# A change to a kernel

A Trainium2 kernel in raw Bass. Each change is traced through the code before it is run; then its result is given, and at the end why.

## The inputs

From the reference program:

~~~python
D_MODEL = 2048
BATCH = 1
SEQ = 128
DEPTH = 1
DEC_BATCH = 1
DEC_SEQ = 512
PAST_LEN = 128
GRID_W = 64
N_MOD = 6
EPS = 1e-6
GLA_HEADS = 4
GLA_DK = D_MODEL // 16
GLA_DV = D_MODEL // 8
GLA_KW = GLA_HEADS * GLA_DK
GLA_VW = GLA_HEADS * GLA_DV
GLA_RANK = 16
GLA_TAU = 16.0
GLA_CHUNK = 64
SWA_HEADS = 16
SWA_KV_HEADS = 4
SWA_GROUP = SWA_HEADS // SWA_KV_HEADS
SWA_HEAD_DIM = 64
SWA_QW = SWA_HEADS * SWA_HEAD_DIM
SWA_KVW = SWA_KV_HEADS * SWA_HEAD_DIM
WINDOW = 128
SWA_BLOCK = 128
ROPE_BASE = 10000.0
N_EXPERTS = 16
EXPERT_FF = D_MODEL // 2
CAPACITY_FACTOR = 2
IN_WIDTHS = (GLA_KW, GLA_KW, GLA_VW, GLA_VW, GLA_RANK, GLA_RANK, SWA_QW, SWA_KVW, SWA_KVW, D_MODEL, D_MODEL)
IN_DIM = 2 * GLA_KW + 2 * GLA_VW + 2 * GLA_RANK + SWA_QW + 2 * SWA_KVW + 2 * D_MODEL
kernel_name = 'hybrid_gla_swa_ec_diffusion_step'
~~~

The reference program's inputs, by name, type and shape:

~~~text
x_prompt: float32 [1, 128, 2048]
x_sample: float32 [1, 512, 2048]
state_gla_fwd: float32 [1, 1, 4, 128, 256]
state_gla_bwd: float32 [1, 1, 4, 128, 256]
cache_k: float32 [1, 1, 128, 4, 64]
cache_v: float32 [1, 1, 128, 4, 64]
c: float32 [1, 2048]
c_ctx: float32 [2048]
w_mod: float32 [1, 2048, 12288]
b_mod: float32 [1, 12288]
g_norm1: float32 [1, 2048]
w_in: float32 [1, 2048, 8736]
w_dec_f: float32 [1, 16, 512]
b_dec_f: float32 [1, 512]
w_dec_b: float32 [1, 16, 512]
b_dec_b: float32 [1, 512]
g_gla: float32 [1, 1024]
attn_sink: float32 [1, 16]
w_branch_a: float32 [1, 1024, 2048]
w_branch_b: float32 [1, 1024, 2048]
w_out: float32 [1, 2048, 2048]
g_norm2: float32 [1, 2048]
w_router: float32 [1, 2048, 16]
w_exp_gate: float32 [1, 16, 2048, 1024]
w_exp_up: float32 [1, 16, 2048, 1024]
w_exp_down: float32 [1, 16, 1024, 2048]
g_final: float32 [2048]
~~~

## The kernel

This version passes the check below. Parts that the changes do not touch are left out, as marked.

~~~python
from contextlib import ExitStack
import numpy as np
import concourse.bass as bass
from concourse import mybir
F32 = mybir.dt.float32
F32R = mybir.dt.float32r
I32 = mybir.dt.int32
U32 = mybir.dt.uint32
ALU = mybir.AluOpType
ACT = mybir.ActivationFunctionType
AX = mybir.AxisListType
ds = bass.ds
P = 128
D = 2048
KT = D // P
LAT, CTX = 512, 128
TOK = LAT + CTX
NT = TOK // P
EPS = 1e-6
BANK = 512
GH, GK, GV, RANK = 4, 128, 256, 16
# ... lines 22 to 27 left out
NE, FF = 16, 1024
FT = FF // P
CAP_L = 2 * LAT // NE
CAP_C = 2 * CTX // NE
CAP = CAP_L + CAP_C
COL_GV = 2 * GH * GK
COL_GR = COL_GV + GH * GV
COL_GA = COL_GR + GH * GV
COL_SQ = COL_GA + 2 * RANK
COL_SKV = COL_SQ + SH * HD
COL_GATE_A = COL_SKV + 2 * SKV * HD
COL_GATE_B = COL_GATE_A + D
GA_TILES = 3
SLOTS = 4
SLOT = 2048
# ... lines 43 to 59 left out
    return 2 * m + 1
EXP_G = 3 * 8
X1_BANKS = (5, 6, 7, 2, 3, 4)
# ... lines 63 to 69 stand in the diff
GRANULES_BY = (2, 4, 4, 4)
DVE_SQUARES = (2, 4)
SP = 4
AHEAD = 3
P_A = 0
P_GATE = P_A + 9 * KT
P_OUT = P_GATE + 4 * 48
MOD_ROWS = [[r for r in range(48) if 3 + 24 * (r // 24) + r % 24 * 21 // 24 == k] for k in range(48)]
GATE_PIECES = ((0, KT), (KT, 8), (KT + 8, KT), (2 * KT + 8, 8))
P_EXP = P_OUT + 4 * KT
# ... lines 80 to 88 left out
    same = i[:, None] // CH == i[None, :] // CH
# ... lines 90 to 92 left out
    before = np.where(i[None, :] >= i[:, None], 0.0, -1e30)
    after = np.where(i[None, :] <= i[:, None], 0.0, -1e30)
# ... lines 95 to 108 left out
U_PLACE = [(5, 0, 3, 0), (6, 0, 4, 0), (5, 1, 3, 0), (6, 1, 4, 0), (5, 0, 7, 3), (6, 0, 8, 4), (5, 1, 7, 3),
# ... lines 110 to 113 left out
        self.eng, self.sem, self.base, self.n = eng, sem, 0, 0
    def step(self, ins):
        ins.then_inc(self.sem, 1)
        self.n += 1
        self.eng.wait_ge(self.sem, self.base + self.n)
# ... lines 119 to 121 left out
        self.per = per
# ... lines 123 to 126 left out
def build(nc, T):
# ... lines 128 to 132 left out
    w_eg = T["w_exp_gate"][0].rearrange("e (g p k) n -> e g p k n", p=P, k=2)
    w_eu = T["w_exp_up"][0].rearrange("e (g p k) n -> e g p k n", p=P, k=2)
    w_ed = T["w_exp_down"][0].rearrange("e (k p) n -> e p k n", p=P)
# ... lines 136 to 143 left out
    def row_bcast(row, n=P):
        return row.partition_broadcast(n)
    with ExitStack() as ctx:
        def sb(name, shape, dt=F32):
            return ctx.enter_context(nc.sbuf_tensor(name, shape, dt))
        def sem(name):
            return ctx.enter_context(nc.semaphore(name))
        ps = ctx.enter_context(nc.psum_tensor("ps", [P, 8, BANK], F32))
        cst = sb("cst", [P, C_END])
        ring = sb("ring", [P, SLOTS, SLOT])
        hT = sb("hT", [P, KT, TOK])
        ar_at = nc.sbuf_base
        ar = sb("ar", [P, 30288])
        modc = sb("modc", [P, BANK])
        cond32 = sb("cond32", [P, KT, 32])
        stat = sb("stat", [P, 2 * NT])
        decay = sb("decay", [P, 4, NCH])
        rs_gla = sb("rs_gla", [P, NT * GH])
        sink = sb("sink", [P, SH])
# ... lines 163 to 169 stand in the diff
        part = decay
        fixT = soft[:, 0, 0:2, :].rearrange("p a b -> p (a b)").rearrange("p (b c) -> p b c", c=2)
        ident = cst[:, C_ID:C_ID + P]
        def area(at, *dims):
            n = int(np.prod(dims))
            v = ar[:, at:at + n]
            if len(dims) == 2:
                v = v.rearrange("p (a b) -> p a b", a=dims[0])
            if len(dims) == 3:
                v = v.rearrange("p (a b c) -> p a b c", a=dims[0], b=dims[1])
            return v
        def split_area(name, at, *dims):
            return nc.alloc_sbuf_tensor_at(name, [P, *dims], F32R, offset=ar_at + 4 * at)
        def hT_area(at, n):
            return hT[:, :, :].rearrange("p k t -> p (k t)")[:, at:at + n]
        modrow = area(29264, 2, BANK)
        junk, junk2 = area(8 * D, D), area(10752, D)
# ... lines 187 to 241 left out
        gt2 = area(28240, D)
# ... lines 243 to 249 left out
        tkT = area(27488, 2, ROWS)
        tkD = area(27584, 2, 16)
        tkI = area(27616, 16)
        aff_sums = area(27632, NT, 16)
        flip = cst[0:CAP_L, C_FLIP:C_FLIP + CAP_L]
# ... lines 255 to 279 stand in the diff
        mr_a, mr_d, s_mT, mb_ld, rows_ld, h_m = (
            sem("mod_rows_by_act"), sem("mod_rows_by_dve"),
            sem("mod_rows_transposed_then_summed"), sem("mod_bias"), sem("rows_loaded"), sem("h_modulated"))
# ... lines 283 to 310 left out
        n2_sq, n2_h, n2_tr, n2_cp, n2_st, lg_pe = (sem("x1_squares_summed_then_rooted"), sem("xs_normed"), sem("x1_transposed"),
                                                   sem("x1T_copied"), sem("x1_scaled_stored"), sem("logits_by_chunk"))
        af_e, af_r, af_tr, af_cp, tk_d, tk_tr, tk_cp = (sem("aff_exp"), sem("aff_rows"), sem("aff_transposed"),
                                                        sem("aff_copied"), sem("topk"), sem("topk_transposed"), sem("topk_ready"))
        gi_cp, xs_ld, xs_tr = sem("gather_index"), sem("xs_then_last_rows_gathered"), sem("xs_transposed")
        hd_s, hd_r, hd_tr, hd_cp, ye_r, ye_st = (
            sem("gate_silu"), sem("hidden_then_last_rows_summed"), sem("hidden_transposed"), sem("hidden_copied_then_last_squares_summed"),
            sem("expert_out"), sem("expert_added"))
        y_ld, y_sq, y_r = [sem(f"states_then_y_loaded{t}") for t in range(NT)], sem("y_rooted"), sem("y_ready")
# ... lines 320 to 324 left out
        def gate_split(sp, n, q, lo, hi):
            first = GATE_PIECES[q][0]
            def mod_sums(k):
                dve = sp.eng
                for r in MOD_ROWS[first + k]:
                    m, kk = r // 4, r % 4
# ... lines 331 to 390 left out
        def copy_pT(act, u):
            for i, _ in enumerate(unit_keys(units[u][0])[1]):
# ... lines 393 to 396 left out
                act.activation(pT_of(u, i), ps[:, turned_bank(n), :], ACT.Copy).then_inc(pt_cp, 1)
        def copy_o(act, u):
            t, g = units[u]
            act.wait_ge(pv_pe, u + 1)
            act.activation(swT[:, 2 * g:2 * g + 2, t * P:(t + 1) * P],
# ... lines 402 to 410 stand in the diff
            else:
                eng.wait_ge(piece_used, last + (SP + 1))
        class Split:
            def __init__(self, eng, high):
                self.eng, self.high = eng, high
            def pieces(self, first, turn, granule, gturn, src, lo, hi, beside=None):
                for k in range(lo, hi):
                    s, g = (first + k) % SP, granule(k) if callable(granule) else granule + k // 4
                    raw = ring[:, g % SLOTS, :].rearrange("p (k n) -> p k n", k=4)[:, k % 4, :]
                    if self.high:
                        if k % 4 == 0:
                            self.eng.wait_ge(slot_ready[g % SLOTS], gturn * 16 + 16 * (g // SLOTS + 1))
                        self.eng.wait_ge(piece_used, turn + (first + k + 1))
                        self.eng.activation(spW[:, s, 0, :], raw, ACT.Copy)
                        self.eng.activation(spX[:, s, 0, :], (src[k] if type(src) is dict else src[:, k, :]), ACT.Copy).then_inc(piece_high, 1)
                    else:
                        self.eng.wait_ge(piece_high, turn + (first + k + 1))
# ... lines 428 to 475 left out
        def _(sync):
            def load(g, src, dst=None):
                first, turn = g
# ... lines 479 to 485 left out
            def k2(v):
                return v.rearrange("p (k n) -> p k n", k=2)
            for t in range(NT):
                sync.dma_start(xrow[:, t, :], x_of[t]).then_inc(x_ld[t], 16)
            for m in (1, 0):
                for q in range(SECTIONS):
                    for j in range(4):
                        cols = slice(m * D + q * BANK, m * D + (q + 1) * BANK)
# ... lines 494 to 504 left out
            loaded = {"W": 0, "M": 0}
            for at, (kind, i) in enumerate(CHUNK_ORDER):
                block, j = loaded[kind] // 4, loaded[kind] % 4
                loaded[kind] += 1
                col = (0, BANK, 2 * BANK, 3 * BANK, COL_GR, COL_GR + BANK, COL_SKV, COL_SQ, COL_SQ + BANK)[i]
# ... lines 510 to 513 left out
            with sync.Fori(0, 4) as n:
                for j in range(12):
                    w, at = (w_a, w_b)[j // 6], j % 6
                    if at < 4:
                        src = w_in[:, 4 * at:4 * at + 4, ds(n * BANK + (COL_GATE_A, COL_GATE_B)[j // 6], BANK)]
                    else:
                        src = w[:, 4 * (at - 4):4 * (at - 4) + 4, ds(n * BANK, BANK)]
                    load((G_GATE + gate_place(j), n * 24), src, k4)
                    cols = ds(n * BANK + 5 * D, BANK) if j >= 8 else ds(n * (2 * BANK) + (3 * D + j // 4 * BANK), BANK)
                    load((G_GATE + mod_place(j), n * 24), w_mod[:, 4 * (j % 4):4 * (j % 4) + 4, cols], k4)
# ... lines 524 to 538 stand in the diff
            sync.wait_ge(piece_used, SP + P_EXP)
            for j in range(2, 5):
                expert(0, j)
# ... lines 542 to 555 stand in the diff
            sync.wait_ge(y_sto, 16 * (NT + 2))
        @block.gpsimd
        def _(pool):
            pool.dma_start(cst[:, 0:P], T["consts"][:, 0:P]).then_inc(rows_ld, 16)
            for at, src in ((0, T["c"][0]), (KT, T["c_ctx"]), (2 * KT, T["b_mod"][0, 0:2 * D]), (4 * KT, T["g_norm1"][0])):
                rows = src.rearrange("(k p) -> k p", p=P)
                pool.dma_start(cond[at:at + rows.shape[0], :], rows).then_inc(rows_ld, 16)
            def mod_load(dst, who, part, s, n=P):
                pool.dma_start(dst, row_bcast(mod_dram[who, part * D:(part + 1) * D], n)).then_inc(s, 16)
# ... lines 565 to 567 left out
            for who in range(2):
                pool.dma_start(mod_dram[who:who + 1, 2 * D:6 * D], T["b_mod"][0:1, 2 * D:6 * D]).then_inc(mb_ld, 16)
# ... lines 570 to 585 left out
            def load_state(s):
                h, dr = s // 2, s % 2
                src = T["state_gla_bwd" if dr else "state_gla_fwd"][0, 0, h]
# ... lines 589 to 641 left out
            for half in range(4):
                cols = slice(half * BANK, (half + 1) * BANK)
# ... lines 644 to 664 left out
            def store_x1(n):
                pool.wait_ge(wo_ev, NT * (n + 1))
                cols = slice(n * BANK, (n + 1) * BANK)
                pool.dma_start(y_dram.rearrange("(t p) d -> p t d", p=P)[:, :, cols], x1[:, :, cols]).then_inc(x1_st, 16)
            def store_scaled(n):
                pool.wait_ge(x1_sc, NT * (n + 1))
                cols = slice(n * BANK, (n + 1) * BANK)
# ... lines 672 to 720 left out
            with pool.Fori(0, NE - 2) as e:
# ... lines 722 to 727 left out
                pool.tensor_copy(sidx[:, :], idxT[0:CAP, ds(e, 1)]).then_inc(pool_step, 1)
# ... lines 729 to 735 left out
            pool.wait_ge(xs_tr, NE)
# ... lines 737 to 740 left out
            pool.wait_ge(pool_step, NE)
            gather(idxT[0:CAP, NE:NE + 1])
# ... lines 743 to 749 stand in the diff
                pool.dma_start(y_of[t], yrow[t]).then_inc(y_sto, 16)
            pool.wait_ge(y_sto, 16 * NT)
            pool.wait_ge(y_r, NT + 1)
            pool.indirect_dma_start(x_out[0], bass.IndirectOffsetOnAxis(ap=sidx[0:CAP_L, :], axis=0), last_rows[0:CAP_L, :], None)\
                .then_inc(y_sto, 16)
            pool.wait_ge(y_r, NT + 2)
            pool.indirect_dma_start(x_out[1], bass.IndirectOffsetOnAxis(ap=gidx[0:CAP_C, :], axis=0), last_prompt[0:CAP_C, :],
                                    None).then_inc(y_sto, 16)
        @block.tensor
        def _(pe):
            def slot(first, turn):
                s = first % SLOTS
                pe.wait_ge(slot_ready[s], turn * 16 + 16 * (first // SLOTS + 1))
                return ring[:, s, :]
            pe.sem_inc(slot_used, SLOTS)
            pe.sem_inc(piece_used, SP)
# ... lines 766 to 1066 left out
            for u, (t, g) in enumerate(units):
                _, blocks = unit_keys(t)
                first = first_block[u]
# ... lines 1070 to 1111 left out
            def mod_sum(n, part, bank_copied=None):
# ... lines 1113 to 1116 left out
                for i in range(4):
                    cols = slice(i % 2 * 2 * P, (i % 2 + 1) * 2 * P)
# ... lines 1119 to 1163 left out
            def x1_transposes(c, t):
                i = NT * c + t
                pe.wait_ge(x1_sc, i + 1)
                bank = X1_BANKS[i % 6]
# ... lines 1168 to 1217 left out
            def turned_rows(i, v):
                pe.transpose(ps[0:CAP_L, 7, i * ROWS:(i + 1) * ROWS], v[0:ROWS, 0:CAP_L], ident[0:ROWS, 0:ROWS]).then_inc(tk_tr, 1)
            def prompt_rows(i, v):
                return pe.matmul(ps[CAP_L:CAP, 7, i * ROWS:(i + 1) * ROWS], v[0:ROWS, 0:CAP_C], ident[0:ROWS, 0:ROWS],
                                 start=True, stop=True)
            pe.wait_ge(tk_d, 1)
            turned_rows(0, vals)
            prompt_rows(0, vals)
            pe.wait_ge(tk_d, 2)
            turned_rows(1, idxf)
            pe.wait_ge(tk_d, 3)
            pe.matmul(ps[0:CAP_L, 6, 0:2 * NE], flip, tkT[0:CAP_L, :, NE:2 * NE], start=True, stop=True).then_inc(tk_tr, 1)
# ... lines 1230 to 1302 stand in the diff
            def x_copies(t):
                for q in range(4):
                    act.wait_ge(h_tr, 4 * t + q + 1)
                    act.activation(hT[:, 4 * q:4 * q + 4, t * P:(t + 1) * P],
                                   ps[:, q, :].rearrange("p (k t) -> p k t", k=4), ACT.Copy).then_inc(h_cp, 1)
# ... lines 1308 to 1315 left out
            def mod_rows(section):
                act.wait_ge(slot_used, SLOTS + 4 * section + 4)
                act.activation(modrow[:, 0, :], ps[:, 7, :], ACT.Copy).then_inc(mr_a, 1)
# ... lines 1319 to 1583 left out
            def copy_x1T(c):
                for t in range(NT):
                    i = NT * c + t
                    act.wait_ge(n2_tr, i + 2)
                    act.activation(x1T[c][:, :, t * P:(t + 1) * P],
                                   ps[:, X1_BANKS[i % 6], :].rearrange("p (k t) -> p k t", k=4), ACT.Copy).then_inc(n2_cp, 1)
# ... lines 1590 to 1592 left out
            act.wait_ge(lg_pe, 1)
            act.activation(x1T[3][:, :, TOK:TOK + 2], kept[:, :, :], ACT.Copy)
            copy_x1T(3)
            act.wait_ge(n2_sq, 1)
            act.activation(stat[:, NT:2 * NT], stat[:, 0:NT], ACT.Sqrt, scale=1.0 / D, bias=epsb[:, :]).then_inc(n2_sq, 1)
            act.wait_ge(lg_pe, 4)
            act.activation(lgT[:, LAT:TOK + 2], ps[:, 1, 0:CTX + 2], ACT.Copy).then_inc(lg_cp, 1)
            act.wait_ge(lg_pe, 5)
            act.activation(lgT[:, 0:LAT], ps[:, 0, :], ACT.Copy).then_inc(lg_cp, 1)
            act.wait_ge(af_e, 1)
# ... lines 1603 to 1673 stand in the diff
        def _(dve):
            ch = Chain(dve, dve_step)
# ... lines 1676 to 1684 left out
            dve.sem_inc(mT_free, 1)
            dve.sem_inc(ye_free, 1)
            dve.sem_inc(ye_r, 1)
# ... lines 1688 to 1819 left out
            def state_chain(s, lo, hi):
# ... lines 1821 to 1824 left out
                for u in range(lo, hi):
                    c = order[u]
                    bank, half, made, _ = U_PLACE[u]
# ... lines 1828 to 1837 left out
                    src, dst = (8, 9) if u == 1 else (u - 2, u - 1)
# ... lines 1839 to 1842 left out
            def out_copies(h):
                for i, b in enumerate((2, 1, 0)):
# ... lines 1845 to 1847 left out
                    src = ps[:, b, 0:n * GV].rearrange("p (t v) -> p t v", t=n)
# ... lines 1849 to 1983 left out
            def scale_x1(n, b):
                cols, who = slice(n * BANK, (n + 1) * BANK), b // 4
# ... lines 1986 to 2055 left out
            dve.tensor_copy(tkT[0:CAP_L], ps[0:CAP_L, 7, 0:2 * ROWS].rearrange("p (v c) -> p v c", v=2)).then_inc(tk_d, 1)
            dve.wait_ge(tk_d, 3)
            dve.wait_ge(tk_tr, 3)
            first, turned = tkT[0:CAP_L, :, 0:NE], ps[0:CAP_L, 6, 0:2 * NE].rearrange("p (v c) -> p v c", v=2)
            ch.step(dve.tensor_tensor(tkD[0:CAP_L], first, turned, ALU.subtract))
            ch.step(dve.scalar_tensor_tensor(tkI[0:CAP_L, :], tkD[0:CAP_L, 0, :], 0.0, tkD[0:CAP_L, 1, :], ALU.is_ge, ALU.mult))
            ch.step(dve.tensor_tensor(tkI[0:CAP_L, :], tkI[0:CAP_L, :], turned[:, 1, :], ALU.add))
            dve.tensor_copy(gidx[0:CAP_L, :], tkI[0:CAP_L, 0:1])
            dve.wait_ge(tk_tr, 4)
            dve.tensor_copy(gidx[CAP_L:CAP, :], ps[CAP_L:CAP, 7, 5 * NE:5 * NE + 1]).then_inc(gi_cp, 1)
            ch.step(dve.tensor_copy(tkT[CAP_L:CAP], ps[CAP_L:CAP, 7, 0:2 * ROWS].rearrange("p (v c) -> p v c", v=2)))
            dve.tensor_copy(idxT[0:CAP_L, 0:NE], tkI[0:CAP_L, 0:NE])
            dve.tensor_copy(idxT[CAP_L:CAP, 0:NE], tkT[CAP_L:CAP, 1, 2 * NE:]).then_inc(tk_cp, 1)
            ch.step(dve.tensor_scalar(tkP[0:CAP_C, :], ps[0:CAP_C, 7, 2 * ROWS + ROWS - 1:3 * ROWS], -float(LAT), None, ALU.add))
# ... lines 2070 to 2097 stand in the diff
                to = ye[0:CAP, :].rearrange("r (k m) -> r k m", k=2)[:, :, lo // 2:hi // 2]
# ... lines 2099 to 2114 stand in the diff
                r = stat[:, NT + t:NT + t + 1]
# ... lines 2116 to 2193 stand in the diff
INS = ["x_prompt", "x_sample", "state_gla_fwd", "state_gla_bwd", "cache_k", "cache_v", "c", "c_ctx", "w_mod", "b_mod",
       "g_norm1", "w_in", "w_dec_f", "b_dec_f", "w_dec_b", "b_dec_b", "g_gla", "attn_sink", "w_branch_a",
       "w_branch_b", "w_out", "g_norm2", "w_router", "w_exp_gate", "w_exp_up", "w_exp_down", "g_final"]
OUTS = [("y_prompt", (1, CTX, D)), ("y_sample", (1, LAT, D)), ("ns_fwd", (1, 1, GH, GK, GV)),
        ("ns_bwd", (1, 1, GH, GK, GV)), ("nk", (1, 1, CTX, SKV, HD)), ("nv", (1, 1, CTX, SKV, HD))]
def kernel(**inputs):
# ... lines 2200 to 2204 left out
    T = {name: nc.dram_tensor(name, a.shape, F32, kind="ExternalInput").ap() for name, a in arrays.items()}
    for name, shape in OUTS:
        T[name] = nc.dram_tensor(name, shape, F32, kind="ExternalOutput").ap()
# ... lines 2208 to 2210 left out
~~~

## The check

Each version is built for the chip and then run in the instruction-level simulator with its race detector on. The run must end, and the outputs must be finite and agree with the reference within bounds. A version can fail by a data race, a semaphore race, a deadlock, NaN or inf, wrong values, a read of memory that it has not written, or a refusal by the build. The simulator fills memory that was never written with NaN and refuses most reads of bytes that still belong to an earlier tile.

## Change 1, to the kernel above

~~~diff
--- before.py
+++ after.py
@@ -63,7 +63,7 @@
 XW = D + 16
 PLACE = (0, 3, 1, 4, 2)
 ROWS = 3 * 16
-ESLOTS = 8
+ESLOTS = 16
 TA, TB = 3 * P, TOK - 3 * P
 SECTIONS = 4
 X_TRANSPOSE = {0: (0, 1), 1: (2,), 2: (3,)}
@@ -163,7 +163,7 @@
         soft = sb("soft", [P, 2, 5, GRP])
         aff = sb("aff", [P, 1, NT + 1, 16])
         idxT = sb("idxT", [P, NE + 2], U32)
-        gateT = sb("gateT", [P, NE])
+        gateT = sb("gateT", [P, 2, NE])
         epsb = sb("epsb", [P, 1])
         gidx = sb("gidx", [CAP, 1], U32)
         sidx = sb("sidx", [CAP, 1], U32)
@@ -255,25 +255,27 @@
         vals, idxf = area(26496, CAP), area(26576, CAP)
         idxu = area(26656, CAP).bitcast(U32)
         xs = area(0, XW)
-        xsT = split_area("split_xsT", XW, 2, KT, CAP)
-        hidT = split_area("split_hidT", XW + 2560, 2, FT, CAP)
-        hid = area(XW + 3840, FF)
-        ye = area(XW + 4864, D)
-        spE = split_area("split_experts", XW + 6912, SP, 2, SLOT)
-        exp_slot = [ring[:, 0, :], ring[:, 1, :]] + [hT_area(i * SLOT, SLOT) for i in range(5)] + [area(XW + 6912 + SP * 2 * SLOT, SLOT)]
+        xsT = area(XW, KT, CAP)
+        hidT = area(XW + 1280, 4, 2 * CAP_L)
+        hidT_c = area(XW + 1792, 4, 48)
+        hid, hid_c = area(XW + 1984, BANK), area(XW + 1984 + BANK, BANK)
+        ye = area(XW + 3008, D)
+        ar_slot = [area(XW + 5056 + i * SLOT, SLOT) for i in range(9)]
+        exp_slot = [ring[:, 0, :], ring[:, 1, :]] + [hT_area(i * SLOT, SLOT) for i in range(5)] + ar_slot[4:] + ar_slot[:4]
         gfin = ring[:, 2, :]
         yrow = [area(0, D), arows, exp_slot[0], exp_slot[1], exp_slot[2]]
         y_part = ring[0:CAP, 3, :]
-        last_rows, last_prompt = area(XW, D), area(XW + 6912, D)
+        last_rows, last_prompt = exp_slot[3], exp_slot[4]
         tkP = area(27712, 1)
         s_cst = sem("consts_loaded")
         slot_ready = [sem(f"slot_ready{s}") for s in range(SLOTS)]
         slot_used = sem("slots_used")
-        exp_ready = [sem(f"expert_slot_ready{s}") for s in range(ESLOTS)]
+        exp_ready = [sem(f"expert_slots_ready{s}") for s in range(ESLOTS // 2)]
         piece_high, piece_ready, piece_used = sem("pieces_high"), sem("pieces_ready"), sem("pieces_used")
-        xs_first, up_half = sem("xs_first_transposed"), sem("up_half_product_then_last_banks")
-        mT_st, mT_free, mT_ld, xs_h, xs_l, hd_h = (sem("merged_stored"), sem("merged_free"), sem("merged_loaded"),
-                                                   sem("xs_high"), sem("xs_low"), sem("hidden_high_then_last_rows_squared"))
+        exp_used = sem("expert_weights_used")
+        xs_first, up_half = sem("xs_first_transposed"), sem("gate_then_prompt_products_then_last_banks")
+        mT_st, mT_free, mT_ld, xs_cp, hd_h = (sem("merged_stored"), sem("merged_free"), sem("merged_loaded"),
+                                              sem("xs_copied"), sem("last_rows_squared"))
         s_condT, s_condS, s_cond0, s_bg, s_eps = (sem("cond_transposed"), sem("cond_silu"), sem("cond_cleared"),
                                                   sem("cond_bias_copied"), sem("eps_set_then_squares_by_dve"))
         s_mT_rd, first_high = sem("mod_rows_read"), sem("first_weights_high")
@@ -402,9 +404,19 @@
                            ps[:, 6, 0:2 * P].rearrange("p (c q) -> p c q", c=2), ACT.Copy).then_inc(pv_cp, 1)
         def parts(*places):
             return [(k, ps[:, b, at * CAP:(at + n) * CAP].rearrange("p (k t) -> p k t", k=n)) for k, b, at, n in places]
-        xs_parts = parts((0, 0, 0, 6), (6, 1, 0, 6), (12, 2, 0, 4))
+        xs_parts = parts((0, 0, 0, 6), (6, 7, 0, 6), (12, 3, 0, 4))
         first_xs_parts = parts((0, 4, 0, 6), (6, 5, 0, 6), (12, 6, 0, 4))
-        hid_parts = parts((0, 2, 0, 4), (4, 3, 0, 4))
+        hid_parts = [(hidT[:, 0:2, :], ps[:, 3, 0:2 * P].rearrange("p (q r) -> p q r", q=2)),
+                     (hidT[:, 2:4, :], ps[:, 1, 0:2 * P].rearrange("p (q r) -> p q r", q=2)),
+                     (hidT_c, ps[:, 2, 0:4 * 48].rearrange("p (q r) -> p q r", q=4))]
+        down_order = [h * 4 + q for q in range(4) for h in range(2)]
+        def exp_loaded(b, j):
+            g = EXP_G * b + j
+            return exp_ready[g % ESLOTS // 2], 32 * (g // ESLOTS + 1)
+        def exp_piece(b, j):
+            return exp_slot[(EXP_G * b + j) % ESLOTS]
+        half_rows = [slice(h * CAP_L, (h + 1) * CAP_L) for h in range(2)]
+        quarter_rows = [slice(32 * g, 32 * g + CAP_C) for g in range(4)]
         def bank_done(eng, done, before, b, last):
             if b < 4:
                 eng.wait_ge(done, before * 4 + (b + 1))
@@ -524,15 +536,16 @@
             with sync.Fori(0, 4) as n:
                 for j in range(4):
                     load((G_OUT + j, n * 4), w_out[:, 4 * j:4 * j + 4, ds(n * BANK, BANK)], k4)
-            def expert(e, j):
-                sync.wait_ge(piece_ready, e * EXP_G + (P_EXP + j + 1 - ESLOTS))
+            def expert(n, g):
+                if type(n) is not int or 2 * EXP_G * n + g >= ESLOTS:
+                    sync.wait_ge(exp_used, n * (2 * EXP_G) + (g + 1 - ESLOTS))
                 sync.sem_inc(loads_issued, 1)
-                at, out = ds(e, 1), exp_slot[j % ESLOTS]
+                at, j, s = ds(n * 2 + g // EXP_G, 1), g % EXP_G, g % ESLOTS
                 if j < 16:
-                    src = (w_eg, w_eu)[j // 8][at, j % 8, :, :, :].squeeze(0)
-                    sync.dma_start(k2(out), src).then_inc(exp_ready[j % ESLOTS], 16)
+                    src = (w_eg, w_eu)[j % 2][at, j // 2, :, :, :].squeeze(0)
+                    sync.dma_start(k2(exp_slot[s]), src).then_inc(exp_ready[s // 2], 16)
                 else:
-                    sync.dma_start(out, w_ed[at, :, j - 16, :].squeeze(0)).then_inc(exp_ready[j % ESLOTS], 16)
+                    sync.dma_start(exp_slot[s], w_ed[at, :, down_order[j - 16], :].squeeze(0)).then_inc(exp_ready[s // 2], 16)
             sync.wait_ge(slot_used, SLOTS + G_OUT + 16)
             for j in range(2):
                 expert(0, j)
@@ -542,14 +555,17 @@
             sync.wait_ge(x1_sc, 4 * NT)
             for j in range(5, 7):
                 expert(0, j)
+            sync.wait_ge(lg_pe, 5)
+            for j in range(7, 12):
+                expert(0, j)
             sync.wait_ge(xs_ld, 16)
-            with sync.Fori(0, NE - 1) as e:
-                for j in range(7, EXP_G):
-                    expert(e, j)
-                for j in range(7):
-                    expert(e + 1, j)
-            for j in range(7, EXP_G):
-                expert(NE - 1, j)
+            for j in range(12, ESLOTS):
+                expert(0, j)
+            with sync.Fori(0, NE // 2 - 1) as n:
+                for g in range(ESLOTS, 2 * EXP_G + ESLOTS):
+                    expert(n, g)
+            for g in range(ESLOTS, 2 * EXP_G):
+                expert(NE // 2 - 1, g)
             sync.wait_ge(kv_st, 32)
             for dr in range(2):
                 sync.wait_ge(st_out[dr], 16 * GH)
@@ -743,7 +759,7 @@
             pool.wait_ge(gi_cp, NE + 1)
             pool.indirect_dma_start(y_part, None, y_dram, bass.IndirectOffsetOnAxis(ap=sidx[:, :], axis=0)).then_inc(xs_ld, 16)
             for t in range(2, NT):
-                pool.wait_ge(piece_ready, (NE - 1) * EXP_G + (P_EXP + 16 + t - 2 + 1))
+                pool.wait_ge(exp_used, (NE - 1) * EXP_G + (10, 10, 12)[t - 2])
                 load_y(t)
             for t in range(NT):
                 pool.wait_ge(y_r, t + 1)
@@ -1230,73 +1246,114 @@
             mm = prompt_rows(1, idxf)
             mm = pe.transpose(ps[0:CAP_C, 7, 2 * ROWS:3 * ROWS], idxf[0:ROWS, 0:CAP_C], ident[0:ROWS, 0:ROWS])
             mm.then_inc(tk_tr, 1)
-            def xs_transposes(lo, hi, done, bank=0):
+            def xs_transposes(lo, hi, done, banks=(0, 7, 3)):
                 for k in range(lo, hi):
                     col = k % 2 * (D // 2) + k // 2 * P
-                    mm = pe.transpose(ps[:, bank + k // 6, (k % 6) * CAP:(k % 6 + 1) * CAP], ye[0:CAP, col:col + P],
+                    mm = pe.transpose(ps[:, banks[k // 6], (k % 6) * CAP:(k % 6 + 1) * CAP], ye[0:CAP, col:col + P],
                                       ident[0:CAP, 0:CAP])
                 mm.then_inc(done, 1)
             def hid_transposes(half):
-                for k in range(4):
-                    col = (4 * half + k) * P
-                    mm = pe.transpose(ps[:, 2 + half, k * CAP:(k + 1) * CAP], hid[0:CAP, col:col + P], ident[0:CAP, 0:CAP])
+                for q in (2 * half, 2 * half + 1):
+                    mm = pe.transpose(ps[:, (3, 1)[half], q % 2 * P:(q % 2 + 1) * P], hid[:, q * P:(q + 1) * P], ident)
+                mm.then_inc(hd_tr, 1)
+            def prompt_hid_transposes():
+                for q in range(4):
+                    mm = pe.transpose(ps[:, 2, q * 48:(q + 1) * 48], hid_c[64:112, q * P:(q + 1) * P], ident[64:112, 64:112])
                 mm.then_inc(hd_tr, 1)
             pe.wait_ge(af_cp, 1)
             for i, (lo, hi, done) in enumerate(((0, 6, tk_tr), (6, 12, xs_first), (12, KT, xs_tr))):
                 pe.wait_ge(n2_h, i + 1)
-                xs_transposes(lo, hi, done, 4)
-            def expert_pe(e, last):
-                def gate_up(j, n, kks):
-                    bank, k0, s = 2 * (j // 8), 2 * (j % 8), j % SP
-                    for kk in kks:
-                        k = k0 + kk
-                        for x, w in ((0, 0), (0, 1), (1, 0)):
-                            for i in n:
-                                col = kk * FF + i * BANK
-                                mm = pe.matmul(ps[0:CAP, bank + i, :], xsT[:, x, k, :], spE[:, s, w, col:col + BANK],
-                                               start=(k == 0 and x == w), stop=(k == KT - 1 and x == 1))
+                xs_transposes(lo, hi, done, (4, 5, 6))
+            def expert_pe(n, b, last):
+                e = n * 2 + b
+                def loaded(j):
+                    s, count = exp_loaded(b, j)
+                    pe.wait_ge(s, n * (32 * 2 * EXP_G // ESLOTS) + count)
+                def sample_pair(p, kind):
+                    w = exp_piece(b, 2 * p + kind)
+                    for k in (2 * p, 2 * p + 1):
+                        for h, rows in enumerate(half_rows):
+                            col = k % 2 * FF + h * BANK
+                            mm = pe.matmul(ps[rows, kind, :], xsT[:, k, 0:CAP_L], w[:, col:col + BANK],
+                                           start=(k == 0), stop=(k == KT - 1), skip_group_check=True)
                     return mm
-                pe.wait_ge(xs_l, e + 1)
-                for j in range(16):
-                    pe.wait_ge(piece_ready, e * EXP_G + (P_EXP + j + 1))
-                    if j < 15:
-                        gate_up(j, (0, 1), (0, 1)).then_inc(piece_used, 1)
+                def prompt_pair(p):
+                    for k in (2 * p, 2 * p + 1):
+                        for g, rows in enumerate(quarter_rows):
+                            col = k % 2 * FF + g % 2 * BANK
+                            mm = pe.matmul(ps[rows, 2, :], xsT[:, k, CAP_L:CAP], exp_piece(b, 2 * p + g // 2)[:, col:col + BANK],
+                                           start=(k == 0), stop=(k == KT - 1), skip_group_check=True)
+                    return mm
+                for p in range(8):
+                    if p % 3 == 0:
+                        pe.wait_ge(xs_cp, e * 3 + (p // 3 + 1))
+                    loaded(2 * p)
+                    if p < 7:
+                        sample_pair(p, 0)
+                        sample_pair(p, 1)
+                        prompt_pair(p).then_inc(exp_used, 2)
                     else:
-                        gate_up(j, (0,), (0, 1)).then_inc(up_half, 1)
-                        gate_up(j, (1,), (0, 1)).then_inc(piece_used, 1)
-                pe.wait_ge(hd_r, 2 * e + 1)
-                hid_transposes(0)
-                pe.wait_ge(hd_s, e + 1)
+                        sample_pair(p, 0).then_inc(up_half, 1)
+                        prompt_pair(p).then_inc(up_half, 1)
+                        sample_pair(p, 1).then_inc(exp_used, 2)
                 if not last:
                     pe.wait_ge(n2_h, e + 4)
-                    xs_transposes(0, 12, xs_first)
-                pe.wait_ge(hd_r, 2 * e + 2)
+                    pe.wait_ge(hd_s, e * 2 + 1)
+                    xs_transposes(0, 6, xs_first)
+                pe.wait_ge(hd_r, e * 3 + 2)
+                hid_transposes(0)
+                if not last:
+                    xs_transposes(6, 12, xs_first)
+                pe.wait_ge(hd_r, e * 3 + 3)
                 hid_transposes(1)
+                prompt_hid_transposes()
                 pe.wait_ge(ye_r, e + 1)
-                if last:
-                    pe.wait_ge(y_sq, 2)
-                def down(k, n, x, w):
-                    return pe.matmul(ps[0:CAP, 4 + n, :], hidT[:, x, k, :], spE[:, (16 + k) % SP, w, n * BANK:(n + 1) * BANK],
-                                     start=(k == 0 and x == w), stop=(k == FT - 1 and x == 1))
-                for k in range(FT):
-                    pe.wait_ge(piece_ready, e * EXP_G + (P_EXP + 16 + k + 1))
-                    if k % 4 == 0:
-                        pe.wait_ge(hd_cp, 2 * e + (k // 4 + 1))
-                    if last and k == FT - 1:
-                        for n in range(4):
-                            for x, w in ((0, 0), (0, 1), (1, 0)):
-                                mm = down(k, n, x, w)
-                            mm.then_inc(up_half, 1)
-                    else:
-                        for x, w in ((0, 0), (0, 1), (1, 0)):
-                            for n in range(4):
-                                mm = down(k, n, x, w)
-                        mm.then_inc(piece_used, 1)
-                    if k == 0 and not last:
-                        xs_transposes(12, KT, xs_tr)
-            with pe.Fori(0, NE - 1) as e:
-                expert_pe(e, False)
-            expert_pe(NE - 1, True)
+                def sample_down(i, c):
+                    k, w = down_order[i], exp_piece(b, 16 + i)
+                    for h, rows in enumerate(half_rows):
+                        col = (2 * h + c) * BANK
+                        mm = pe.matmul(ps[rows, 4 + c, :], hidT[:, k % 4, half_rows[k // 4]], w[:, col:col + BANK],
+                                       start=(i == 0), stop=(i == FT - 1), skip_group_check=True)
+                    return mm
+                def prompt_down(i):
+                    k, w = down_order[i], exp_piece(b, 16 + i)
+                    for g, rows in enumerate(quarter_rows):
+                        mm = pe.matmul(ps[rows, 6, :], hidT_c[:, k % 4, k // 4 * 32:k // 4 * 32 + CAP_C], w[:, g * BANK:(g + 1) * BANK],
+                                       start=(i == 0), stop=(i == FT - 1), skip_group_check=True)
+                    return mm
+                pe.wait_ge(hd_cp, e * 3 + 1)
+                loaded(16)
+                for i in range(2):
+                    sample_down(i, 0)
+                    sample_down(i, 1)
+                pe.wait_ge(hd_cp, e * 3 + 2)
+                if not last:
+                    xs_transposes(12, KT, xs_tr)
+                for i in range(2, FT - 2 if last else FT):
+                    if i % 2 == 0:
+                        loaded(16 + i)
+                    sample_down(i, 0)
+                    sample_down(i, 1)
+                    if i == 2:
+                        pe.wait_ge(hd_cp, e * 3 + 3)
+                    prompt_down(i - 2).then_inc(exp_used, 1)
+                if not last:
+                    for i in range(FT - 2, FT):
+                        prompt_down(i).then_inc(exp_used, 1)
+                    return
+                loaded(16 + FT - 2)
+                for i in range(FT - 4, FT):
+                    mm = prompt_down(i)
+                mm.then_inc(up_half, 1)
+                for c in range(2):
+                    for i in range(FT - 2, FT):
+                        mm = sample_down(i, c)
+                    mm.then_inc(up_half, 1)
+            with pe.Fori(0, NE // 2 - 1) as n:
+                for b in range(2):
+                    expert_pe(n, b, False)
+            expert_pe(NE // 2 - 1, 0, False)
+            expert_pe(NE // 2 - 1, 1, True)
         @block.scalar
         def _(act):
             ch = Chain(act, act_step)
@@ -1603,71 +1660,49 @@
             act.activation(aff[:, 0, 0:NT], aff[:, 0, 0:NT], ACT.Exp).then_inc(af_e, 1)
             act.wait_ge(x1_st, 16 * 4)
             act.wait_ge(n2_st, 16 * 6)
-            def copy_xs(lo, hi):
-                for dst, src in xs_parts[lo:hi]:
-                    a = act.activation(xsT[:, 0, dst:dst + src.shape[1], :], src, ACT.Copy)
-                a.then_inc(xs_h, 1)
-            def copy_hid(e, half):
-                act.wait_ge(hd_tr, 2 * e + (half + 1))
-                dst, src = hid_parts[half]
-                act.activation(hidT[:, 0, dst:dst + 4, :], src, ACT.Copy).then_inc(hd_h, 1)
-            def split_expert(e, lo, hi):
-                for j in range(lo, hi):
-                    s = j % SP
-                    act.wait_ge(exp_ready[j % ESLOTS], e * (16 * EXP_G // ESLOTS) + 16 * (j // ESLOTS + 1))
-                    act.wait_ge(piece_used, e * EXP_G + (P_EXP + j + 1))
-                    act.activation(spE[:, s, 0, :], exp_slot[j % ESLOTS], ACT.Copy).then_inc(piece_high, 1)
-            split_expert(0, 0, AHEAD)
+            def copy_xs(part):
+                dst, src = part
+                act.activation(xsT[:, dst:dst + src.shape[1], :], src, ACT.Copy).then_inc(xs_cp, 1)
+            def copy_hid(e, part):
+                act.wait_ge(hd_tr, e * 3 + (part + 1))
+                dst, src = hid_parts[part]
+                act.activation(dst, src, ACT.Copy).then_inc(hd_cp, 1)
+            def silu(e):
+                act.wait_ge(up_half, e * 2 + 1)
+                act.activation(hid, ps[:, 0, :], ACT.Silu).then_inc(hd_s, 1)
+                act.wait_ge(up_half, e * 2 + 2)
+                act.activation(hid_c[64:112, :], ps[0:48, 2, :], ACT.Silu).then_inc(hd_s, 1)
             for i, done in enumerate((tk_tr, xs_first, xs_tr)):
                 act.wait_ge(done, 1 if i else 5)
-                dst, src = first_xs_parts[i]
-                act.activation(xsT[:, 0, dst:dst + src.shape[1], :], src, ACT.Copy).then_inc(xs_h if i else af_cp, 1)
+                copy_xs(first_xs_parts[i])
             def y_square(t):
                 act.wait_ge(y_ld[t], 16 * GH // 2 + 16 if t < 4 else 16)
-                if t < 2:
-                    act.wait_ge(ye_r, NE)
-                    junk = ps[:, 4:8, :]
-                else:
-                    act.wait_ge(hd_cp, 2 * NE)
-                    junk = ps[:, 0:4, :]
+                act.wait_ge(hd_cp, 3 * NE)
+                junk = ps[:, 0:4, :]
                 ch.step(act.activation(junk.rearrange("p b n -> p (b n)"), yrow[t], ACT.Square, accum_out=stat[:, t:t + 1]))
                 act.activation(stat[:, NT + t:NT + t + 1], stat[:, t:t + 1], ACT.Sqrt, scale=1.0 / D,
                                bias=epsb[:, :]).then_inc(y_sq, 1)
             def expert_act(e, last):
-                split_expert(e, AHEAD, 13)
-                act.wait_ge(piece_used, e * EXP_G + (SP + P_EXP + 8))
-                act.activation(hid[0:CAP, :], ps[0:CAP, 0:2, :].rearrange("p b n -> p (b n)"), ACT.Silu).then_inc(hd_s, 1)
+                silu(e)
+                for part in range(3):
+                    copy_hid(e, part)
                 if last:
-                    split_expert(e, 13, 16)
-                    y_square(0)
-                    split_expert(e, 16, 17)
-                    y_square(1)
-                    split_expert(e, 17, 19)
-                else:
-                    split_expert(e, 13, 19)
-                copy_hid(e, 0)
-                copy_hid(e, 1)
-                if last:
-                    split_expert(e, 19, 21)
-                    for t in range(2, NT):
+                    for t in range(NT):
                         y_square(t)
-                        split_expert(e, 19 + t, 20 + t)
                     return
-                act.wait_ge(xs_first, e + 2)
-                copy_xs(0, 2)
-                split_expert(e, 19, 20)
+                for i in range(2):
+                    act.wait_ge(xs_first, e * 2 + (i + 2))
+                    copy_xs(xs_parts[i])
                 act.wait_ge(xs_tr, e + 2)
-                copy_xs(2, 3)
-                split_expert(e, 20, EXP_G)
-                split_expert(e + 1, 0, AHEAD)
+                copy_xs(xs_parts[2])
             with act.Fori(0, NE - 1) as e:
                 expert_act(e, False)
             expert_act(NE - 1, True)
-            for n in range(4):
-                act.wait_ge(hd_r, 2 * NE + n + 1)
+            for i, n in enumerate((0, 2, 1, 3)):
+                act.wait_ge(hd_r, 3 * NE + i + 1)
                 act.activation(ps[0:CAP, n, :], ye[0:CAP, n * BANK:(n + 1) * BANK], ACT.Square,
                                accum_out=part[0:CAP, n, 0:1]).then_inc(hd_h, 1)
-            act.wait_ge(hd_cp, 2 * NE + 1)
+            act.wait_ge(hd_cp, 3 * NE + 1)
             act.activation(part[0:CAP, 1, 1:2], part[0:CAP, 0, 1:2], ACT.Sqrt, scale=1.0 / D,
                            bias=epsb[0:CAP, :]).then_inc(hd_h, 1)
         @block.vector
@@ -2070,28 +2105,28 @@
             dve.memset(idxT[:, NE:NE + 1], 0).then_inc(tk_cp, 1)
             dve.wait_ge(tk_cp, 2)
             dve.tensor_copy(idxT[0:CAP_C, NE:NE + 1], tkP[0:CAP_C, :]).then_inc(tk_cp, 1)
-            dve.tensor_tensor(gateT[0:CAP_L, :], first[:, 0, :], turned[:, 0, :], ALU.max)
-            dve.tensor_copy(gateT[CAP_L:CAP, :], tkT[CAP_L:CAP, 0, 2 * NE:]).then_inc(tk_cp, 1)
-            def low_xs(some_parts):
-                for dst, src in some_parts:
-                    n = src.shape[1]
-                    a = dve.tensor_tensor(xsT[:, 1, dst:dst + n, :], src, xsT[:, 0, dst:dst + n, :].bitcast(F32),
-                                          ALU.subtract)
-                return a
-            def hid_product(half):
-                cols = slice(half * BANK, (half + 1) * BANK)
-                dve.tensor_tensor(hid[0:CAP, cols], hid[0:CAP, cols], ps[0:CAP, 2 + half, :], ALU.mult).then_inc(hd_r, 1)
-            def low_hid(e, half):
-                dve.wait_ge(hd_h, 2 * e + (half + 1))
-                dst, src = hid_parts[half]
-                dve.tensor_tensor(hidT[:, 1, dst:dst + 4, :], src, hidT[:, 0, dst:dst + 4, :].bitcast(F32),
-                                  ALU.subtract).then_inc(hd_cp, 1)
-            def low_expert(e, lo, hi):
-                for j in range(lo, hi):
-                    s = j % SP
-                    dve.wait_ge(piece_high, e * EXP_G + (P_EXP + j + 1))
-                    dve.tensor_tensor(spE[:, s, 1, :], exp_slot[j % ESLOTS], spE[:, s, 0, :].bitcast(F32), ALU.subtract)\
-                       .then_inc(piece_ready, 1)
+            ch.step(dve.memset(gateT[:, 1, :], 0.0))
+            for rows in half_rows:
+                dve.tensor_tensor(gateT[rows, 0, :], first[:, 0, :], turned[:, 0, :], ALU.max)
+            dve.tensor_copy(gateT[quarter_rows[2], 1, :], tkT[CAP_L:CAP, 0, 2 * NE:])
+            dve.tensor_copy(gateT[quarter_rows[3], 1, :], tkT[CAP_L:CAP, 0, 2 * NE:]).then_inc(tk_cp, 1)
+            def hid_products(e, col):
+                dve.wait_ge(hd_s, e * 2 + 2)
+                v = hid_c[64:112, :]
+                dve.scalar_tensor_tensor(v, v, gateT[64:112, 1, col], ps[64:112, 2, :], ALU.mult, ALU.mult).then_inc(hd_r, 1)
+                dve.wait_ge(exp_used, e * EXP_G + 16)
+                for half in range(2):
+                    v = hid[:, half * 2 * P:(half + 1) * 2 * P]
+                    dve.scalar_tensor_tensor(v, v, gateT[:, 0, col], ps[:, 1, half * 2 * P:(half + 1) * 2 * P],
+                                             ALU.mult, ALU.mult).then_inc(hd_r, 1)
+            def sample_rows(h, c):
+                lo = (2 * h + c.start) * BANK
+                cols = slice(lo, lo + (c.stop - c.start) * BANK)
+                src = ps[half_rows[h], 4 + c.start:4 + c.stop, :].rearrange("p b n -> p (b n)")
+                return dve.tensor_tensor(ye[0:CAP_L, cols], src, gt2[0:CAP_L, cols], ALU.mult)
+            def prompt_rows(g):
+                cols = slice(g * BANK, (g + 1) * BANK)
+                return dve.tensor_tensor(ye[CAP_L:CAP, cols], ps[quarter_rows[g], 6, :], gt2[CAP_L:CAP, cols], ALU.mult)
             def norm_xs(lo, hi):
                 def halves(v):
                     return v[0:CAP, lo:hi].rearrange("r (m k) -> r k m", k=2)
@@ -2099,16 +2134,10 @@
                 dve.scalar_tensor_tensor(to, halves(xs), xs[0:CAP, D:D + 1], halves(arows), ALU.mult, ALU.add).then_inc(n2_h, 1)
             dve.wait_ge(br_ld, 64)
             dve.wait_ge(ga_is, 1)
-            low_expert(0, 0, 2)
             dve.wait_ge(xs_ld, 16)
             norm_xs(0, 768)
             norm_xs(768, 1536)
             norm_xs(1536, D)
-            dve.wait_ge(af_cp, 2)
-            low_xs(first_xs_parts[:1]).then_inc(xs_l, 1)
-            low_expert(0, 2, AHEAD)
-            dve.wait_ge(xs_h, 2)
-            low_xs(first_xs_parts[1:])
             def y_scale(t):
                 dve.wait_ge(gf_ld, 16)
                 dve.wait_ge(y_sq, t + 1)
@@ -2116,78 +2145,53 @@
                 ch.step(dve.reciprocal(r, r))
                 dve.scalar_tensor_tensor(yrow[t], yrow[t], r, gfin, ALU.mult, ALU.mult).then_inc(y_r, 1)
             def last_expert_dve(e):
-                low_expert(e, AHEAD, 17)
-                y_scale(0)
-                low_expert(e, 17, 18)
-                dve.wait_ge(hd_s, e + 1)
-                dve.wait_ge(up_half, e + 1)
-                hid_product(0)
-                dve.wait_ge(piece_used, e * EXP_G + (SP + P_EXP + 16))
-                hid_product(1)
-                low_hid(e, 0)
-                low_expert(e, 18, 19)
-                low_hid(e, 1)
-                low_expert(e, 19, 20)
-                y_scale(1)
-                for t in range(2, NT):
-                    low_expert(e, 18 + t, 19 + t)
-                    if t > 2:
-                        y_scale(t - 1)
-                low_expert(e, 23, EXP_G)
-                y_scale(NT - 1)
+                hid_products(e, slice(e, e + 1))
+                for t in range(NT):
+                    y_scale(t)
                 dve.wait_ge(ye_free, e + 1)
                 dve.wait_ge(xs_ld, 16 * (NE + 1))
-                def add_part(n):
+                def add_part(i, n):
                     cols = slice(n * BANK, (n + 1) * BANK)
-                    dve.wait_ge(ye_r, NE + n + 1)
+                    dve.wait_ge(ye_r, NE + i + 1)
                     dve.tensor_tensor(ye[0:CAP, cols], ye[0:CAP, cols], y_part[:, cols], ALU.add).then_inc(hd_r, 1)
-                for n in range(4):
-                    cols = slice(n * BANK, (n + 1) * BANK)
-                    dve.wait_ge(up_half, NE + n + 1)
-                    dve.scalar_tensor_tensor(ye[0:CAP, cols], ps[0:CAP, 4 + n, :], gateT[0:CAP, e:e + 1], gt2[0:CAP, cols],
-                                             ALU.mult, ALU.mult).then_inc(ye_r, 1)
-                    if n:
-                        add_part(n - 1)
-                add_part(3)
-                dve.wait_ge(hd_r, 2 * NE + 4)
+                quarters = (0, 2, 1, 3)
+                dve.wait_ge(up_half, 2 * NE + 1)
+                for g in range(4):
+                    prompt_rows(g)
+                for i, n in enumerate(quarters):
+                    if i % 2 == 0:
+                        dve.wait_ge(up_half, 2 * NE + 2 + i // 2)
+                    sample_rows(n // 2, slice(n % 2, n % 2 + 1)).then_inc(ye_r, 1)
+                    if i:
+                        add_part(i - 1, quarters[i - 1])
+                add_part(3, 3)
+                dve.wait_ge(hd_r, 3 * NE + 4)
                 for n in range(2):
                     cols = slice(2 * n * BANK, 2 * (n + 1) * BANK)
                     a = dve.tensor_tensor(last_rows[0:CAP, cols], ye[0:CAP, cols], gfin[0:CAP, cols], ALU.mult)
                 ch.step(a)
-                dve.wait_ge(hd_h, 2 * NE + 4)
+                dve.wait_ge(hd_h, 4)
                 dve.tensor_reduce(part[0:CAP, 0, 1:2], part[0:CAP, :, 0:1].rearrange("p c t -> p t c"), AX.X, ALU.add)\
                    .then_inc(hd_cp, 1)
-                dve.wait_ge(hd_h, 2 * NE + 5)
+                dve.wait_ge(hd_h, 5)
                 r = part[0:CAP, 1, 1:2]
                 ch.step(dve.reciprocal(r, r))
                 v = last_rows[0:CAP_L, :]
                 dve.tensor_scalar(v, v, r[0:CAP_L, :], None, ALU.mult).then_inc(y_r, 1)
                 dve.tensor_scalar(last_prompt[0:CAP_C, :], last_rows[CAP_L:CAP, :], r[CAP_L:CAP, :], None, ALU.mult).then_inc(y_r, 1)
             def expert_dve(e):
-                low_expert(e, AHEAD, 10)
                 dve.wait_ge(xs_ld, e * 16 + 32)
                 dve.wait_ge(ye_free, e + 1)
                 norm_xs(0, D)
-                low_expert(e, 10, 18)
-                dve.wait_ge(hd_s, e + 1)
-                dve.wait_ge(up_half, e + 1)
-                hid_product(0)
-                dve.wait_ge(piece_used, e * EXP_G + (SP + P_EXP + 16))
-                hid_product(1)
-                low_hid(e, 0)
-                low_expert(e, 18, 19)
-                low_hid(e, 1)
-                dve.wait_ge(xs_h, 2 * e + 3)
-                low_xs(xs_parts[:2])
-                low_expert(e, 19, 20)
-                dve.wait_ge(xs_h, 2 * e + 4)
-                low_xs(xs_parts[2:]).then_inc(xs_l, 1)
-                low_expert(e, 20, EXP_G)
-                low_expert(e + 1, 0, AHEAD)
-                dve.wait_ge(piece_used, e * EXP_G + (SP + P_EXP + EXP_G))
+                hid_products(e, ds(e, 1))
+                dve.wait_ge(exp_used, e * EXP_G + EXP_G)
+                dve.wait_ge(xs_tr, e + 2)
                 dve.wait_ge(g2_ld, 32)
-                dve.scalar_tensor_tensor(ye[0:CAP, :], ps[0:CAP, 4:8, :].rearrange("p b n -> p (b n)"),
-                                         gateT[0:CAP, ds(e, 1)], gt2[0:CAP, :], ALU.mult, ALU.mult).then_inc(ye_r, 1)
+                for g in range(4):
+                    prompt_rows(g)
+                for h in range(2):
+                    a = sample_rows(h, slice(0, 2))
+                a.then_inc(ye_r, 1)
             with dve.Fori(0, NE - 1) as e:
                 expert_dve(e)
             last_expert_dve(NE - 1)
~~~

### Trace

1. Hunks in order.
- ESLOTS goes from 8 to 16 and gateT becomes [P, 2, 16].
- xsT, hidT, hidT_c, hid, hid_c, ye, ar_slot, exp_slot, last_rows and last_prompt are placed again. exp_ready becomes 8 semaphores, exp_used and xs_cp are new, and xs_h, xs_l and spE go.
- xs_parts moves to banks 0, 7, 3. hid_parts uses banks 3, 1, 2. down_order, exp_loaded, exp_piece, half_rows and quarter_rows are new.
- The sync loads are reordered. load_y waits on exp_used.
- The PE expert body uses plain fp32 with column tiles. The ACT and DVE expert bodies, the gate product and the tail counts are rewritten.

2. Space. CAP = 64 + 16 = 80 and XW = 2064. xsT takes 1280, hidT 4·128 = 512 (ends +1792), hidT_c 192 (+1984), hid and hid_c 1024 (+3008), ye 2048 (+5056), and nine slots 18432 (+23488 = 25552). The old layout filled 0 to 2064+25344 = 27408 without a gap. The new one lies inside it, below `vals` at 26496. gateT grows by 64 bytes.

3. Early loads. Slots 7..11 are ar_slot[4:], floats 15312..25552, and load after `sync.wait_ge(lg_pe, 5)`. Could something there still be live? x1T is last read by the logits matmuls that lg_pe closes. The placements of x1, x1T and lgT are left out, so this stays a residual risk and no fault is shown. Slots 12..15 (7120..15312) load after xs_ld 16.

4. Do loads 0..6 miss their old piece_ready wait? `slot_used ≥ SLOTS + G_OUT + 16` precedes slots 0 and 1, piece_used ≥ SP+P_EXP precedes 2..4, and x1_sc precedes 5 and 6. The lines that increment slot_used are left out. These three waits are unchanged.

5. Slot cycle. g = 24b + j, and 48 % 16 = 0. Trip n=0: g=16 waits exp_used ≥ 1, met at 2 after pair 0, whose last matmuls read slots 0 and 1. Trip n=3: g=40 waits 144+25 = 169, reached once piece 24 of that pair of experts is used. Tail: n=7, g=47 waits 336+32 = 368, which is 15·24+8. Loads total 16 + 7·48 + 32 = 384 = 16·24. Down pieces: `prompt_down(i - 2).then_inc(exp_used, 1)` counts piece i-2 after both of its users.

6. Do two DMAs on one semaphore confuse the count? The Trainium skill's DMA page warns that in-flight transfers sharing a semaphore can fill each other's count. Here PE waits for 32·(turn+1), the whole sum of both. The next turn's first load needs exp_used past a piece that PE used only after that wait. Per n the step is 32·48/16 = 96, and the counts match.

7. Gate and up arithmetic. Piece j%2 selects gate or up, and j//2 the k pair. Bank 0 rows 0:64 and 64:128 hold gate columns 0..511 and 512..1023, and bank 1 holds up. Bank 2 quarters hold gate halves at 0 and 32 and up halves at 64 and 96. The starts at k=0 lie in different quadrants. The PSUM page gives the zero region as bank × written quadrants, so h=1's start leaves h=0 alone.

8. Does the Silu over `ps[0:48, 2, :]` read unwritten rows 16:32? copy_x1T reads all 128 partitions and 512 columns of bank 2 after x1 transposes, so the bank was filled. Later prompt_hid_transposes rewrites columns 0:192 with finite data. Rows 80:96 of hid_c are multiplied by zeros from `memset(gateT[:, 1, :], 0.0)`, which is stepped before the copies, and hidT_c columns 16:32 are never used.

9. Gate scaling. gateT rows 0:64 and 64:128 both carry the sample gates, and rows 64:80 and 96:112 the prompt ones. Scaling the hidden rows before a linear down product is equal to the old scaling after it. The SBUF operands of each product start together (0 or 64). In prompt_rows, ye and gt2 start at 64 and only the PSUM input is at another quadrant.

10. Transposes and down. hid_c[64:112] with ident[64:112, 64:112] gives 48 columns: half 0 at 0:16, half 1 at 32:48, matching `k // 4 * 32`. down_order is 0,4,1,5,2,6,3,7. i=0,1 needs quarter 0 (hd_cp +1), i=2,3 quarter 1 (+1), and i≥4 quarters 2,3 (+2). Prompt products start after +3. Outputs: (2h+c)·512 in banks 4, 5 and g·512 in bank 6 agree with sample_rows and prompt_rows.

11. Bank turnover.
- Bank 0: xs_transposes(0,6) waits hd_s 2e+1, and the next expert's matmul waits xs_cp 3(e+1)+1.
- Bank 1: DVE's reads end at hd_r 3e+3, and ACT's copy at hd_cp 3e+2.
- Bank 2: readers end before hd_r 3e+3, and the copy at hd_cp 3e+3 is waited at i=2.
- Bank 3: the hid copy ends before hd_cp 3e+2, then xs(12,16) writes. Next time xs_cp is waited at p=6 before hid_transposes(0).
- Bank 7: its xs copy is covered by that same p=6 wait.
- Banks 4..6 wait ye_r e+1.

12. Counts. xs_first is 1 initially then +2 per expert, and ACT waits 2e+2 and 2e+3. xs_tr is waited at e+2. n2_h starts at 3, waited at e+4. xs_cp is 3 per expert, with p = 0, 3, 6 matching k = 0, 6, 12. hd_tr, hd_r and hd_cp are 3 each; up_half and hd_s are 2. DVE writes the product into ye only after xs_tr e+2, so PE's reads of the normed rows are over.

13. Is there a wait cycle? For e=0, DVE norms after gather and ye_free, then takes hd_s 2 and exp_used 16, neither needing that norm. PE then needs n2_h 4 and hd_s 1, then hd_r 2 and 3, and ACT copies on hd_tr. PE blocks on no xs copy until the next expert. Each has an earlier producer.

14. Last expert. b=1 puts j=8,9,10 in slots 0,1,2, so load_y waits of +10, +10, +12 cover them. exp_used ends at +20. last_rows (slot 3, j=11) and last_prompt (slot 4, j=12) are written after up_half 2·16+3. Squares into banks 0..3 follow hd_cp 48, when PE uses only 4..6. up_half 33, 34, 35 mark bank 6, bank 4, bank 5, and DVE takes quarters 0,2 then 1,3. ACT waits hd_r 48+i+1 in the same order. hd_h now reaches 4 and 5, and hd_cp 49 comes from DVE.

15. Weighing. No printed line yields a race, a cycle or a wrong value. The riskiest visible access is the read of bank 2's unused rows, closed by the earlier full-bank x1 transposes and the zeroed gate rows. The unseen area map for loads 7..11 is the main remaining doubt, a possible race only. The forecast is a pass.

Verdict before the run: it passes the check (chance of passing: 80 in 100).

### Result

The version passed the check. It also gave the right result on a Trainium2 chip.

## Why change 1 passed

A near version failed with a data race:

~~~text
PsumBankConflict: PSUM bank conflict (core 0): PE WRITE(ps) and the earlier PE WRITE(ps) both use PSUM bank 2, partitions 0-31, and nothing orders them: the earlier instruction is PE instruction #8137 and engine PE is only synchronized with PE instructions through #8117. PSUM collision: two Tensor Engine matmuls from different row tiles (stationary operands at SBUF partitions 64 and 96, tiling mode 32x128) write the same PSUM bank quadrant (partitions 0-127 and 0-127) without ordering. The PE array runs different row tiles of one tiling mode concurrently; on trn2 this is NRT error 1004 (PSUM_COLLISION) at 4 or more fp32 columns per matmul and silently wrong sums at 1-2 columns.
[cut]
~~~

From that version to this one (the hunks that bear on the fault; 4 others are left out):

~~~diff
--- before.py
+++ after.py
@@ -1247,5 +1247,5 @@
             mm = pe.transpose(ps[0:CAP_C, 7, 2 * ROWS:3 * ROWS], idxf[0:ROWS, 0:CAP_C], ident[0:ROWS, 0:ROWS])
             mm.then_inc(tk_tr, 1)
-            def xs_transposes(lo, hi, done, banks=(7, 0, 1)):
+            def xs_transposes(lo, hi, done, banks=(0, 7, 3)):
                 for k in range(lo, hi):
                     col = k % 2 * (D // 2) + k // 2 * P
@@ -1258,7 +1258,6 @@
                 mm.then_inc(hd_tr, 1)
             def prompt_hid_transposes():
-                for f in range(FT):
-                    rows, q = quarter_rows[2 + f // 4], f % 4
-                    mm = pe.transpose(ps[:, 2, f * CAP_C:(f + 1) * CAP_C], hid_c[rows, q * P:(q + 1) * P], ident[rows, rows])
+                for q in range(4):
+                    mm = pe.transpose(ps[:, 2, q * 48:(q + 1) * 48], hid_c[64:112, q * P:(q + 1) * P], ident[64:112, 64:112])
                 mm.then_inc(hd_tr, 1)
             pe.wait_ge(af_cp, 1)
~~~

The easiest place to break was the prompt half's turn through the PE array. The near version looped over `rows, q = quarter_rows[2 + f // 4], f % 4`. It transposed `hid_c` rows 64:80 and 96:112 separately into bank 2, with no semaphore between them. Its message names that: stationary operands at partitions 64 and 96, tiling mode 32x128, one PSUM bank.

The deciding rule stands in the message and in the Trainium skill's PSUM page: different row tiles of one mode may not write one bank × quadrant unsynchronised. Here each transpose takes `hid_c[64:112, q * P:(q + 1) * P]` with `ident[64:112, 64:112]`, so all four share one row position. `hidT_c` is 4 × 48 here and read at `k // 4 * 32`. The 16 unused rows between are zeroed by `memset(gateT[:, 1, :], 0.0)` times finite old data.

The same edit moves the xs banks from 7, 0, 1 to 0, 7, 3. With `pe.wait_ge(xs_cp, e * 3 + (p // 3 + 1))`, p = 0 waits for the first copy alone. Bank 0 is then free, and banks 7 and 3 are not written before p = 6 has waited. The near version's wait is not among its printed hunks. If it was the same, p = 0 would write banks 0 and 1 while the second and third parts could be uncopied: a possible second hazard, which the printed message does not report.

The trace in hindsight. The forecast was right. Step 11 decided most: its bank turnover for 0, 1, 2, 3 and 7 recounts correctly and closes the xs copy hazard. Step 8 rightly closes bank 2's unused rows, though the lines that write the x1 transposes there are partly left out.

One risk was not tested: step 10 takes the 48-row transposes for their column layout and never asks which row tiles write bank 2, which is what failed nearby. Step 7 treats quadrants for column outputs only.

Steps 3 and 4 rested on left-out lines (the area map, the increments of `slot_used`). The pass shows no conflict for loads 7 to 11 or for the early slots in the simulated run, and the chip result was right too.

To carry over. When small transposes or matmuls replace full-height ones, list the start partition of each stationary operand beside its PSUM bank and quadrant: two row tiles of one tiling mode may not share them unordered. When banks are rotated, match each bank's next writer to the exact copy count it waits for.
